# Input projections of both mixers computed part by part, with the product started on the high half of the weights

A Trainium2 kernel in raw Bass, reviewed for correctness before it was run.

## The reference

~~~python
import math
import jax, jax.numpy as jnp
from jax import lax
import numpy as np
D_MODEL = 2048
BATCH = 1
SEQ = 256
DEPTH = 2
DEC_BATCH = 8
DEC_SEQ = 8
PAST_LEN = 2048
PAGE_SIZE = 128
M_HEADS = 8
M_DQK = D_MODEL // (2 * M_HEADS)
M_DV = D_MODEL // M_HEADS
M_CHUNK = 64
GATE_CAP = 15.0
H_DK = 128
H_HEADS = D_MODEL // H_DK
H_DV = D_MODEL // H_HEADS
H_FDIM = H_HEADS * H_DK
H_CHUNK = 32
FF_DIM = -(-8 * D_MODEL // (3 * 256)) * 256
N_MLSTM = (DEPTH + 1) // 2
N_HGRN = DEPTH // 2
M_IN = 2 * M_HEADS * M_DQK + 2 * M_HEADS * M_DV + 2 * M_HEADS
H_IN = 2 * H_FDIM + 2 * H_HEADS * H_DV
EPS = 1e-6
kernel_name = 'hybrid_mlstm_hgrn2_step'
def rms_norm(x, g):
    x32 = x.astype(jnp.float32)
    return x32 * lax.rsqrt(jnp.mean(x32 * x32, axis=-1, keepdims=True) + EPS) * g.astype(jnp.float32)
def to_chunks(a, L):
    B, T = a.shape[:2]
    return a.reshape(B, T // L, L, *a.shape[2:]).swapaxes(0, 1)
def from_chunks(a):
    NC, B, L = a.shape[:3]
    return a.swapaxes(0, 1).reshape(B, NC * L, *a.shape[3:])
def soft_cap(z):
    return GATE_CAP * jnp.tanh(z / GATE_CAP)
def mlstm_mixer(h, C0, n0, m0, w_in, b_gates, head_g, w_out):
    B, T, _ = h.shape
    proj = h @ w_in.astype(jnp.float32)
    s1 = M_HEADS * M_DQK
    s2 = M_HEADS * M_DV
    q, k, v, o, ig, fg = jnp.split(proj, [s1, 2 * s1, 2 * s1 + s2, 2 * s1 + 2 * s2, 2 * s1 + 2 * s2 + M_HEADS], axis=-1)
    q = q.reshape(B, T, M_HEADS, M_DQK)
    k = k.reshape(B, T, M_HEADS, M_DQK) * (M_DQK ** -0.5)
    v = v.reshape(B, T, M_HEADS, M_DV)
    b32 = b_gates.astype(jnp.float32)
    ig = soft_cap(ig + b32[:M_HEADS])
    lf = jax.nn.log_sigmoid(soft_cap(fg + b32[M_HEADS:]))
    L = math.gcd(T, M_CHUNK)
    causal = jnp.tril(jnp.ones((L, L), dtype=bool))
    def body(carry, xs):
        C, n, m = carry
        qc, kc, vc, igc, lfc = xs
        b = jnp.cumsum(lfc, axis=1)
        dlog = b[:, :, None, :] - b[:, None, :, :] + igc[:, None, :, :]
        dlog = jnp.where(causal[None, :, :, None], dlog, -jnp.inf)
        inter = b + m[:, None, :]
        m_t = jnp.maximum(inter, jnp.max(dlog, axis=2))
        w_intra = jnp.exp(dlog - m_t[:, :, None, :])
        w_inter = jnp.exp(inter - m_t)
        s = jnp.einsum('bthc,bjhc->btjh', qc, kc) * w_intra
        num = jnp.einsum('btjh,bjhv->bthv', s, vc) + w_inter[..., None] * jnp.einsum('bthc,bhcv->bthv', qc, C)
        den = jnp.sum(s, axis=2) + w_inter * jnp.einsum('bthc,bhc->bth', qc, n)
        hc = num / jnp.maximum(jnp.abs(den), jnp.exp(-m_t))[..., None]
        b_last = b[:, -1]
        g = b_last[:, None, :] - b + igc
        m_new = jnp.maximum(b_last + m, jnp.max(g, axis=1))
        w = jnp.exp(g - m_new[:, None, :])
        decay = jnp.exp(b_last + m - m_new)
        C_new = decay[..., None, None] * C + jnp.einsum('bjh,bjhc,bjhv->bhcv', w, kc, vc)
        n_new = decay[..., None] * n + jnp.einsum('bjh,bjhc->bhc', w, kc)
        return (C_new, n_new, m_new), hc
    carry0 = (C0.astype(jnp.float32), n0.astype(jnp.float32), m0.astype(jnp.float32))
    (C, n, m), hs = lax.scan(body, carry0, (to_chunks(q, L), to_chunks(k, L), to_chunks(v, L), to_chunks(ig, L), to_chunks(lf, L)))
    hs = rms_norm(from_chunks(hs), head_g.reshape(M_HEADS, M_DV))
    out = (hs.reshape(B, T, M_HEADS * M_DV) * jax.nn.sigmoid(o)) @ w_out.astype(jnp.float32)
    return out, C, n, m
def hgrn2_mixer(h, S0, lb, w_in, gn_g, w_out):
    B, T, _ = h.shape
    proj = h @ w_in.astype(jnp.float32)
    q, fpre, iv, g = jnp.split(proj, [H_FDIM, 2 * H_FDIM, 2 * H_FDIM + H_HEADS * H_DV], axis=-1)
    f = lb + (1.0 - lb) * jax.nn.sigmoid(fpre)
    lf = jnp.log(f).reshape(B, T, H_HEADS, H_DK)
    k = (1.0 - f).reshape(B, T, H_HEADS, H_DK)
    q = q.reshape(B, T, H_HEADS, H_DK) * (H_DK ** -0.5)
    iv = iv.reshape(B, T, H_HEADS, H_DV)
    L = math.gcd(T, H_CHUNK)
    causal = jnp.tril(jnp.ones((L, L), dtype=bool))
    def body(S, xs):
        qc, kc, lfc, ic = xs
        A = jnp.cumsum(lfc, axis=1)
        diff = jnp.where(causal[None, :, :, None, None], A[:, :, None] - A[:, None, :], -jnp.inf)
        wd = jnp.exp(diff)
        s = jnp.einsum('bthc,bjhc,btjhc->btjh', qc, kc, wd)
        oc = jnp.einsum('btjh,bjhv->bthv', s, ic) + jnp.einsum('bthc,bhcv->bthv', qc * jnp.exp(A), S)
        A_last = A[:, -1]
        S_new = jnp.exp(A_last)[..., None] * S + jnp.einsum('bjhc,bjhv->bhcv', kc * jnp.exp(A_last[:, None] - A), ic)
        return S_new, oc
    S, os_ = lax.scan(body, S0.astype(jnp.float32), (to_chunks(q, L), to_chunks(k, L), to_chunks(lf, L), to_chunks(iv, L)))
    o = rms_norm(from_chunks(os_), gn_g.reshape(H_HEADS, H_DV)).reshape(B, T, H_HEADS * H_DV)
    out = (o * jax.nn.silu(g)) @ w_out.astype(jnp.float32)
    return out, S
def swiglu_ffn(h, w_up, w_down):
    a, u = jnp.split(h @ w_up.astype(jnp.float32), 2, axis=-1)
    return (jax.nn.silu(a) * u) @ w_down.astype(jnp.float32)
def trunk(x, mC, mn, mm, hS, norm_mix_g, norm_ffn_g, norm_final_g, mlstm_w_in, mlstm_b_gates,
          mlstm_head_norm_g, mlstm_w_out, hgrn_w_in, hgrn_lower_bounds, hgrn_g_norm_g, hgrn_w_out,
          ffn_w_up, ffn_w_down):
    lb_all = jnp.cumsum(jax.nn.softmax(hgrn_lower_bounds.astype(jnp.float32), axis=0), axis=0)
    lb_all = lb_all - lb_all[0]
    Cs, ns, ms, Ss = [], [], [], []
    for i in range(DEPTH):
        h = rms_norm(x, norm_mix_g[i])
        j = i // 2
        if i % 2 == 0:
            out, C, n, m = mlstm_mixer(h, mC[j], mn[j], mm[j], mlstm_w_in[j], mlstm_b_gates[j],
                                       mlstm_head_norm_g[j], mlstm_w_out[j])
            Cs.append(C); ns.append(n); ms.append(m)
        else:
            out, S = hgrn2_mixer(h, hS[j], lb_all[i], hgrn_w_in[j], hgrn_g_norm_g[j], hgrn_w_out[j])
            Ss.append(S)
        x = x + out.astype(x.dtype)
        x = x + swiglu_ffn(rms_norm(x, norm_ffn_g[i]), ffn_w_up[i], ffn_w_down[i]).astype(x.dtype)
    y = rms_norm(x, norm_final_g).astype(x.dtype)
    return y, jnp.stack(Cs), jnp.stack(ns), jnp.stack(ms), jnp.stack(Ss)
def setup_inputs(seed: int = 0) -> dict:
    key = jax.random.key(seed)
    ks = jax.random.split(key, 24)
    nrm = jax.random.normal
    f32 = jnp.float32
    return {
        'x_prompt': nrm(ks[0], (BATCH, SEQ, D_MODEL), f32),
        'x_sample': nrm(ks[1], (DEC_BATCH, DEC_SEQ, D_MODEL), f32),
        'state_mlstm_C': 0.5 * nrm(ks[2], (N_MLSTM, DEC_BATCH, M_HEADS, M_DQK, M_DV), f32),
        'state_mlstm_n': jnp.abs(nrm(ks[3], (N_MLSTM, DEC_BATCH, M_HEADS, M_DQK), f32)),
        'state_mlstm_m': nrm(ks[4], (N_MLSTM, DEC_BATCH, M_HEADS), f32),
        'state_hgrn_S': 0.5 * nrm(ks[5], (N_HGRN, DEC_BATCH, H_HEADS, H_DK, H_DV), f32),
        'norm_mix_g': 1.0 + 0.02 * nrm(ks[6], (DEPTH, D_MODEL), f32),
        'norm_ffn_g': 1.0 + 0.02 * nrm(ks[7], (DEPTH, D_MODEL), f32),
        'norm_final_g': 1.0 + 0.02 * nrm(ks[8], (D_MODEL,), f32),
        'mlstm_w_in': nrm(ks[9], (N_MLSTM, D_MODEL, M_IN), f32) * D_MODEL ** -0.5,
        'mlstm_b_gates': jnp.concatenate([0.1 * nrm(ks[10], (N_MLSTM, M_HEADS), f32),
                                          3.0 + 3.0 * jax.random.uniform(ks[11], (N_MLSTM, M_HEADS), f32)], axis=-1),
        'mlstm_head_norm_g': 1.0 + 0.02 * nrm(ks[12], (N_MLSTM, M_HEADS * M_DV), f32),
        'mlstm_w_out': nrm(ks[13], (N_MLSTM, M_HEADS * M_DV, D_MODEL), f32) * (M_HEADS * M_DV) ** -0.5,
        'hgrn_w_in': nrm(ks[14], (N_HGRN, D_MODEL, H_IN), f32) * D_MODEL ** -0.5,
        'hgrn_lower_bounds': 0.1 * nrm(ks[15], (DEPTH, H_FDIM), f32),
        'hgrn_g_norm_g': 1.0 + 0.02 * nrm(ks[16], (N_HGRN, H_HEADS * H_DV), f32),
        'hgrn_w_out': nrm(ks[17], (N_HGRN, H_HEADS * H_DV, D_MODEL), f32) * (H_HEADS * H_DV) ** -0.5,
        'ffn_w_up': nrm(ks[18], (DEPTH, D_MODEL, 2 * FF_DIM), f32) * D_MODEL ** -0.5,
        'ffn_w_down': nrm(ks[19], (DEPTH, FF_DIM, D_MODEL), f32) * FF_DIM ** -0.5,
    }
def reference(x_prompt, x_sample, state_mlstm_C, state_mlstm_n, state_mlstm_m, state_hgrn_S,
              norm_mix_g, norm_ffn_g, norm_final_g, mlstm_w_in, mlstm_b_gates, mlstm_head_norm_g,
              mlstm_w_out, hgrn_w_in, hgrn_lower_bounds, hgrn_g_norm_g, hgrn_w_out, ffn_w_up, ffn_w_down):
    B = x_prompt.shape[0]
    zC = jnp.zeros((N_MLSTM, B, M_HEADS, M_DQK, M_DV), jnp.float32)
    zn = jnp.zeros((N_MLSTM, B, M_HEADS, M_DQK), jnp.float32)
    zm = jnp.zeros((N_MLSTM, B, M_HEADS), jnp.float32)
    zS = jnp.zeros((N_HGRN, B, H_HEADS, H_DK, H_DV), jnp.float32)
    y_prompt, C_p, n_p, m_p, S_p = trunk(
        x_prompt, zC, zn, zm, zS, norm_mix_g, norm_ffn_g, norm_final_g, mlstm_w_in, mlstm_b_gates,
        mlstm_head_norm_g, mlstm_w_out, hgrn_w_in, hgrn_lower_bounds, hgrn_g_norm_g, hgrn_w_out,
        ffn_w_up, ffn_w_down)
    y_sample, C_s, n_s, m_s, S_s = trunk(
        x_sample, state_mlstm_C, state_mlstm_n, state_mlstm_m, state_hgrn_S, norm_mix_g, norm_ffn_g,
        norm_final_g, mlstm_w_in, mlstm_b_gates, mlstm_head_norm_g, mlstm_w_out, hgrn_w_in,
        hgrn_lower_bounds, hgrn_g_norm_g, hgrn_w_out, ffn_w_up, ffn_w_down)
    return (y_prompt, y_sample, C_p, n_p, m_p, S_p, C_s, n_s, m_s, S_s)
_drawn_inputs = setup_inputs
def setup_inputs(seed=0):
    import zlib
    import numpy as np
    out = dict(_drawn_inputs(seed))
    spreads = {}
    factors = {'norm_final_g': 8.181,
     'mlstm_head_norm_g': 3.888,
     'hgrn_g_norm_g': 21.439,
     'norm_ffn_g': 2.93}
    for name, (base, spread) in spreads.items():
        noise = np.random.default_rng([zlib.crc32(name.encode()), seed]).standard_normal(out[name].shape)
        drawn = base * np.exp(spread * noise) if base else spread * noise
        out[name] = __import__('jax').numpy.asarray(drawn.astype(out[name].dtype))
    for name, factor in factors.items():
        out[name] = (out[name] * factor).astype(out[name].dtype)
    return out
~~~

## The kernel before

This version passed the check below.

Parts that the change does not touch are left out, as marked.

~~~python
from contextlib import ExitStack
import concourse.bass as bass
from concourse import mybir
P = 128
D = 2048
KT = D // P
TP = 256
NB, TB = 8, 8
TS = NB * TB
T = TP + TS
MH, MDV = 8, 256
HH = 16
FF = 5632
GROUPS = ((0, 16), (16, 16), (32, 12))
EPS = 1e-6
CAP = 15.0
SEG = 64
LEVELS = (32, 16, 8, 4, 2, 1)
QK_SCALE = float(P) ** -0.5
FAR = 1e30
F32 = mybir.dt.float32
F32R = mybir.dt.float32r
I8 = mybir.dt.int8
ALU = mybir.AluOpType
ACT = mybir.ActivationFunctionType
EXP_LN_SET = "natural_log_exp_and_others"
class Phase:
    def __init__(self, name, base, iters, per, k, ring, raw_before, weights, rows, columns, banks=2):
        self.name, self.base, self.iters, self.per, self.k = name, base, iters, per, k
        self.ring, self.raw_before, self.weights, self.rows, self.columns = ring, raw_before, weights, rows, columns
        self.banks = banks
        self.end = base + iters * per
    def landed(self, it, s):
        return self.raw_before[s % self.ring] + it * (self.per // self.ring) + s // self.ring + 1
def plan(w_m_in, w_m_out, w_h_in, w_h_out, w_up, w_down):
    phases, raw = [], [0, 0, 0, 0]
    def add(name, iters, per, k, weights, row0, columns, ring=4, banks=2):
        rows = weights.rearrange("(k p) m -> p k m", p=P)[:, row0:row0 + k, :]
        base = phases[-1].end if phases else 0
        phases.append(Phase(name, base, iters, per, k, ring, list(raw), weights, rows, columns, banks))
        for slot in range(ring):
            raw[slot] += iters * per // ring
    def ffn(layer):
        for g, (first, n) in enumerate(GROUPS):
            add(f"up{layer}{g}", n // 2, 4, KT, w_up[layer], 0,
                [((first + s // 2) * P + (s % 2) * FF, 2 * P) for s in range(4)], banks=4)
            add(f"down{layer}{g}", 4, 4, n, w_down[layer], first, [(s * P, 4 * P) for s in range(4)])
    q, k, v, o = 0, MH * P, 2 * MH * P, 2 * MH * P + MH * MDV
    add("m_in", MH, 6, KT, w_m_in, 0,
# ... lines 50 to 59 left out
def trunk(nc, x_prompt, x_sample, C_in, n_in, m_in, S_in, norm_mix_g, norm_ffn_g, norm_final_g,
# ... lines 61 to 66 left out
    with ExitStack() as ctx:
        ctx.enter_context(nc.allow_non_contiguous_dma(reason="64 stabilisers and 16 biases, one word each"))
        def sb(name, shape, dt=F32):
            return ctx.enter_context(nc.sbuf_tensor(name, shape, dt))
        def sem(name):
            return ctx.enter_context(nc.semaphore(name))
        x = sb("x", [P, KT, T])
        h_hi = sb("h_hi", [P, KT, T], F32R)
        h_lo = sb("h_lo", [P, KT, T], F32R)
        g_hi = sb("g_hi", [P, KT, T], F32R)
        g_lo = sb("g_lo", [P, KT, T], F32R)
        raw = sb("raw", [P, 4, KT * P])
        w_hi = sb("w_hi", [P, 2, KT * P], F32R)
        w_lo = sb("w_lo", [P, 2, KT * P], F32R)
        ident = sb("ident", [P, P])
        ones = sb("ones", [P, P])
# ... lines 83 to 96 left out
        GAIN_MIX, GAIN_FFN, GAIN_FINAL, GAIN_M, GAIN_H = (0, KT), (2 * KT, 3 * KT), 4 * KT, 5 * KT, 6 * KT
        ARENA = 9200
        arena = sb("arena", [P, ARENA])
        class Carve:
            def __init__(self, at=0):
                self.at = at
            def __call__(self, *shape, parts=P):
# ... lines 104 to 108 left out
                self.at += n
                return v.rearrange("p (a b) -> p a b", a=shape[0]) if len(shape) == 2 else v
        NROWS = 2 * T + NB + TS
        R_DECAY, R_INTER, R_EM = T, T + NB, T + NB + TS
# ... lines 113 to 146 left out
        C = raw[:, 3, :].rearrange("p (b v) -> p b v", b=NB)
# ... lines 148 to 158 left out
        S = carve(NB, P)
# ... lines 160 to 171 left out
        bank = [ctx.enter_context(nc.psum_tensor(f"bank{i}", [P, 512], F32)) for i in range(8)]
        MX = bank[2:8]
        raw_landed = [sem(f"raw_landed{i}") for i in range(4)]
        passed = sem("passed")
        hi_done, lo_done = sem("hi_done"), sem("lo_done")
        gemm_done, evac_done = sem("gemm_done"), sem("evac_done")
        X_PARTS = ((0, 4), (4, 10), (10, KT))
        x_landed = [sem(f"x_landed{i}") for i in range(len(X_PARTS))]
# ... lines 180 to 201 left out
        g_p, g_c = [sem(f"g_products{i}") for i in range(3)], [sem(f"g_copied{i}") for i in range(3)]
        g_ikept, g_kkept, g_kseq, g_o, g_sq, g_sum, g_rstd = (sem("g_" + n) for n in ("ikept", "kkept", "kseq", "o", "sq", "sum", "rstd"))
        g_S, g_full, g_hi_done, g_gated = sem("g_S"), sem("g_full"), sem("g_hi_done"), sem("g_gated")
        S_landed, S_stored = sem("S_landed"), sem("S_stored")
        f_a, f_sig_done, f_hidden = sem("f_a"), sem("f_sig_done"), sem("f_hidden")
        y_gained, y_turned, y_kept = sem("y_gained"), sem("y_turned"), sem("y_kept")
        y_scaled_dve, y_scaled_act, y_stored = sem("y_scaled_dve"), sem("y_scaled_act"), sem("y_stored")
        def apart(engine):
            engine.sem_inc(passed, 1)
        def load_tile(sp, ph, it, s):
            n = ph.base + it * ph.per + s
            base, step = ph.columns[s]
            column = base + it * step if isinstance(it, int) else sp.snap(base + it * step)
            freed = n - 3 + 1
            need(sp, lo_done, freed if isinstance(it, int) else sp.snap(freed))
            if not isinstance(it, int):
                apart(sp)
            sp.dma_start(raw[:, s % ph.ring, 0:ph.k * P].rearrange("p (k m) -> p k m", k=ph.k),
                         ph.rows[:, :, bass.ds(column, P)]).then_inc(raw_landed[s % ph.ring], 16)
        def split_high(act, ph, it, s):
            n = ph.base + it * ph.per + s
            act.wait_ge(raw_landed[s % ph.ring], ph.landed(it, s) * 16)
            need(act, gemm_done, n - 1)
            act.activation(w_hi[:, s % 2, 0:ph.k * P], raw[:, s % ph.ring, 0:ph.k * P],
                           ACT.Copy).then_inc(hi_done, 1)
        def split_low(dve, ph, it, s):
            n = ph.base + it * ph.per + s
            dve.wait_ge(hi_done, n + 1)
            dve.tensor_tensor(w_lo[:, s % 2, 0:ph.k * P], raw[:, s % ph.ring, 0:ph.k * P],
                              w_hi[:, s % 2, 0:ph.k * P].bitcast(F32), ALU.subtract).then_inc(lo_done, 1)
        def product_steps(pe, ph, s, ks, hi, lo, before_k=None):
            out = bank[s % ph.banks][:, 0:T]
            for k in ks:
                if before_k:
                    before_k(k)
                tile_hi = w_hi[:, s % 2, k * P:(k + 1) * P]
                tile_lo = w_lo[:, s % 2, k * P:(k + 1) * P]
                pe.matmul(out, tile_hi, hi[:, k, :], start=(k == 0), stop=False)
                pe.matmul(out, tile_hi, lo[:, k, :], start=False, stop=False)
                last = pe.matmul(out, tile_lo, hi[:, k, :], start=False, stop=(k == ph.k - 1))
            return last
        def products(pe, ph, it, s, hi, lo, before_k=None):
            n = ph.base + it * ph.per + s
            pe.wait_ge(lo_done, n + 1)
            product_steps(pe, ph, s, range(ph.k), hi, lo, before_k).then_inc(gemm_done, 1)
        NORM_GAIN = (GAIN_MIX[0], GAIN_FFN[0], GAIN_MIX[1], GAIN_FFN[1], None)
        def x_tile_act(act, r, j, parity):
            act.wait_ge(x_done, r * KT + j + 1)
            apart(act)
            if NORM_GAIN[r] is not None:
                act.activation(h_hi[:, bass.ds(j, 1), :], x[:, bass.ds(j, 1), :], ACT.Copy,
                               scale=gains[:, bass.ds(NORM_GAIN[r] + j, 1)]).then_inc(x_hi_done, 1)
            need(act, sumsq_ready, r * KT + j - 1)
            apart(act)
            act.activation(square[:, parity, :], x[:, bass.ds(j, 1), :], ACT.Square).then_inc(x_sq_done, 1)
        def x_tile_dve(dve, r, j, parity, first):
            if NORM_GAIN[r] is not None:
                dve.wait_ge(x_hi_done, r * KT + j + 1)
                dve.scalar_tensor_tensor(h_lo[:, bass.ds(j, 1), :], x[:, bass.ds(j, 1), :],
                                         gains[:, bass.ds(NORM_GAIN[r] + j, 1)],
                                         h_hi[:, bass.ds(j, 1), :].bitcast(F32),
                                         ALU.mult, ALU.subtract).then_inc(x_lo_done, 1)
            dve.wait_ge(x_sq_done, r * KT + j + 1)
            if first:
                dve.tensor_scalar(sumsq, square[:, parity, :], 1.0, None, ALU.mult).then_inc(sumsq_ready, 1)
            else:
                dve.tensor_tensor(sumsq, sumsq, square[:, parity, :], ALU.add).then_inc(sumsq_ready, 1)
            dve.drain()
            if r == 4:
                need(dve, y_turned, j - 1)
                apart(dve)
                dve.tensor_scalar(y_T[:, parity:parity + 1, :], x[:, bass.ds(j, 1), :],
                                  gains[:, bass.ds(GAIN_FINAL + j, 1)], None, ALU.mult).then_inc(y_gained, 1)
        def norm_pe(pe, r):
            pe.wait_ge(sumsq_ready, (r + 1) * KT)
            pe.matmul(MX[5][:, 0:T], ones[:, :], sumsq, start=True, stop=True).then_inc(sum_done, 1)
        def norm_act(act, r, evacuated):
            act.preload_act_table_set(EXP_LN_SET)
            need(act, evac_done, evacuated)
            act.wait_ge(sum_done, r + 1)
            act.activation(rstd[:, :], MX[5][:, 0:T], ACT.Ln, scale=1.0 / D, bias=eps_col[:, :])
            act.drain()
            act.activation(rstd[:, :], rstd[:, :], ACT.Exp, scale=-0.5).then_inc(rstd_ready, 1)
        M_IN, M_OUT, H_IN, H_OUT = by_name["m_in"], by_name["m_out"], by_name["h_in"], by_name["h_out"]
        def halves(v, l):
            v = v.rearrange("p (n h r) -> p n h r", h=2, r=l)
            return v[:, :, 0, :], v[:, :, 1, :]
        def level_width(l):
            return T if 2 * l <= TB else TP
        block = ctx.enter_context(nc.Block())
        @block.sync
        def _(sp):
# ... lines 294 to 299 left out
            for ph in phases:
                for s in range(ph.per):
                    if ph is M_OUT and s == 3:
                        sp.wait_ge(C_stored, MH * 32)
                    load_tile(sp, ph, 0, s)
                if ph.iters > 1:
                    with sp.Fori(1, ph.iters) as it:
                        for s in range(ph.per):
                            load_tile(sp, ph, it, s)
            for part in range(2):
                c = slice(part * D // 2, (part + 1) * D // 2)
                for b, (dst, n) in enumerate(((y_prompt[0, 0:P, :], P), (y_prompt[0, P:TP, :], P),
                                              (y_sample.rearrange("a b d -> (a b) d"), TS))):
                    if b == 1:
                        sp.wait_ge(y_scaled_act, part + 1)
                    else:
                        sp.wait_ge(y_scaled_dve, 2 * part + (1 if b == 0 else 2))
                    sp.dma_start(dst[:, c], y_tok[0:n, b, c]).then_inc(y_stored, 16)
            sp.wait_ge(y_stored, 96)
        @block.gpsimd
        def _(pool):
# ... lines 321 to 372 left out
            for v, blocks, n, l in levels:
                outer = [[0, blocks]] if blocks > 1 else []
                pool.affine_select(out=v, in_=v, pattern=outer + [[-2 * l, n], [0, l]], compare_op=ALU.is_ge,
                                   fill=0.0, base=0, channel_multiplier=1)
# ... lines 377 to 381 left out
            for v, blocks, n, l in levels:
                outer = [[0, blocks]] if blocks > 1 else []
                last = pool.affine_select(out=v, in_=v, pattern=outer + [[2 * l, n], [0, l]], compare_op=ALU.is_ge,
                                          fill=0.0, base=l - 1, channel_multiplier=-1)
# ... lines 386 to 405 left out
            pool.wait_ge(n_stored, 32)
            pool.wait_ge(evac_done, H_IN.base + 1)
            pool.dma_start(S, S_src[0]).then_inc(S_landed, 16)
            def store_S(h):
# ... lines 410 to 421 left out
        def _(act):
# ... lines 423 to 429 left out
            for j in range(KT):
                x_tile_act(act, 0, j, j % 2)
                if j == 0:
                    act.wait_ge(wg_landed, 16)
                    act.wait_ge(wg_zero, 2)
                    wide = w_hi[:, 1, :].rearrange("p (k m) -> p k m", k=KT)
                    act.activation(wide[:, :, 0:MH], wg_raw[:, :, 0:MH], ACT.Copy)
                    act.activation(wide[:, :, 32:32 + MH], wg_raw[:, :, MH:], ACT.Copy).then_inc(wg_hi_ready, 1)
            act.wait_ge(consts_ready, 1)
            def gate_rows():
# ... lines 440 to 449 left out
                act.activation(bound_cols[:, 0:2, :], bound_cols[:, 0:2, :], ACT.Exp).then_inc(lb_exp, 1)
                split_high(act, M_IN, 0, 2)
                act.wait_ge(gates_summed, 1)
                act.activation(rows8[:, R_EM:R_EM + T], row_m[0:MH], ACT.Exp, scale=-1.0)
# ... lines 454 to 473 left out
            def m6(h):
                act.wait_ge(m_num, h + 1)
                act.activation(den, MX[1][:, 0:T], ACT.Abs).then_inc(m_abs, 1)
                act.wait_ge(evac_done, M_IN.base + 6 * h + 6)
                act.activation(oT, oT, ACT.Sigmoid).then_inc(m_sig, 1)
                act.wait_ge(m_hs, h + 1)
# ... lines 480 to 486 left out
            def m_body(it, before):
                for s in range(6):
                    if not (s in (1, 2) and isinstance(it, int)):
                        split_high(act, M_IN, it, s)
                    if s == 0 and isinstance(it, int):
                        act.wait_ge(gates_done, 1)
                        split_high(act, M_IN, it, 1)
                        norm_act(act, 0, 0)
                        gate_rows()
# ... lines 496 to 506 left out
            def keep_y(j, parity):
                act.wait_ge(y_turned, j + 1)
                apart(act)
                tile = MX[parity]
                at = j * P if isinstance(j, int) else act.snap(j * P)
                act.activation(y_tok[:, 0:2, bass.ds(at, P)], tile[:, 0:TP].rearrange("p (b c) -> p b c", b=2), ACT.Copy)
                act.activation(y_tok[0:TS, 2:3, bass.ds(at, P)],
# ... lines 514 to 568 left out
            def h2(h):
                act.wait_ge(evac_done, H_IN.base + 4 * h + 2)
                act.activation(hf, hf, ACT.Sigmoid)
                act.activation(hg_sig, hg, ACT.Sigmoid).then_inc(g_fsig, 1)
# ... lines 573 to 655 left out
        def _(dve):
            dve.memset(w_hi[:, 1, :].bitcast(F32), 0.0).then_inc(wg_zero, 1)
            dve.memset(w_lo[:, 1, :].bitcast(F32), 0.0).then_inc(wg_zero, 1)
            dve.wait_ge(cols_turned, 1)
            dve.tensor_copy(gains[:, :], bank[2][:, 0:7 * KT]).then_inc(cols_kept, 1)
            dve.drain()
            for j in range(KT + 1):
                if j < KT:
                    dve.wait_ge(x_turned, j + 1)
                    dve.tensor_copy(x[:, j, :], bank[j % 2][:, 0:T]).then_inc(x_done, 1)
                if j > 0:
                    x_tile_dve(dve, 0, j - 1, (j - 1) % 2, j == 1)
# ... lines 668 to 674 left out
            def gate_rows():
# ... lines 676 to 710 left out
                M = rows8[:, 0:T]
# ... lines 712 to 749 left out
            def m_evac(h, s):
                out, scale = ((kT, QK_SCALE), (vT[:, 0, :], None), (vT[:, 1, :], None), (qT, None),
                              (oT[:, 0, :], None), (oT[:, 1, :], None))[s]
                dve.wait_ge(gemm_done, M_IN.base + 6 * h + s + 1)
                evac_scaled(M_IN, None, out, scale, b=s % 2).then_inc(evac_done, 1)
            def head_col(v, h):
                return v[:, bass.ds(h, 1)]
# ... lines 757 to 860 left out
            def x_evac(ph, r, it, s):
                j = it * 4 + s
                dve.wait_ge(gemm_done, ph.base + j + 1)
                add = dve.tensor_tensor(x[:, bass.ds(j, 1), :], x[:, bass.ds(j, 1), :],
                                        bank[s % ph.banks][:, 0:T].rearrange("p (a t) -> p a t", a=1), ALU.add)
# ... lines 866 to 885 left out
            def ffn(layer, r_in, previous):
                for g, (first, n) in enumerate(GROUPS):
                    up, down = by_name[f"up{layer}{g}"], by_name[f"down{layer}{g}"]
                    pairs = layer * (FF // P) + first
                    def evac(it, s):
                        u, pair = s // 2, it * 2 + s // 2
                        dve.wait_ge(gemm_done, up.base + it * 4 + s + 1)
                        if s % 2 == 0:
                            evac_scaled(up, None, fa[:, u, :], b=s).then_inc(evac_done, 1)
# ... lines 895 to 907 left out
                    for s in range(4):
                        split_low(dve, up, 0, s)
                        if s == 0:
                            x_evac(previous, r_in if g == 0 else None, 3, 3)
                        else:
                            if g == 0 and s == 1:
                                dve.wait_ge(rstd_ready, r_in + 1)
                            evac(0, s - 1)
                    with dve.Fori(1, up.iters) as it:
                        for s in range(4):
                            split_low(dve, up, it, s)
                            evac(it if s else it - 1, s - 1 if s else 3)
                    x_phase(down, r_in + 1 if g == len(GROUPS) - 1 else None, {0: lambda: evac(up.iters - 1, 3)})
                    previous = down
            def m_end0():
# ... lines 923 to 931 left out
            def h_evac(h, s):
                out, scale = ((hf, None), (hg, None), (hq, QK_SCALE), (hi_T, None))[s]
                dve.wait_ge(gemm_done, H_IN.base + 4 * h + s + 1)
                evac_scaled(H_IN, None, out, scale, b=s % 2).then_inc(evac_done, 1)
            def segment_ends(v, w):
                v = v.rearrange("p (n w) -> p n w", w=w)
                return v, v[:, :, w - 1:w].to_broadcast(tuple(v.shape))
            def pair_diffs(h, i):
                for u in range(2):
                    l = LEVELS[2 * i + u]
                    w = level_width(l)
                    A = hA[:, 0:w].rearrange("p (n r) -> p n r", r=2 * l)
# ... lines 944 to 946 left out
            def pair_factors(h, i):
                dve.wait_ge(g_pairexp[i], h + 1)
                for u in range(2):
                    l = LEVELS[2 * i + u]
                    w = level_width(l)
                    first, second = halves(pair[:, u, 0:w], l)
                    dve.tensor_tensor(first, first, halves(hk[:, 0:w], l)[0], ALU.mult)
                    last = dve.tensor_tensor(second, second, halves(hq[:, 0:w], l)[1], ALU.mult)
                last.then_inc(g_pair[i], 1)
            def take_level(li, mx):
                l = LEVELS[li] if li < len(LEVELS) else 1
                w = level_width(l)
                dve.drain()
# ... lines 960 to 1049 left out
            def h_body(it, one_back, two_back):
                for s in range(4):
                    split_low(dve, H_IN, it, s)
                    if s:
                        h_evac_late = s - 1
# ... lines 1055 to 1058 left out
                    elif one_back is not None:
                        h_evac(one_back, 3)
                    else:
                        x_evac(by_name["down02"], 2, 3, 3)
                    h_tail(s, one_back, two_back)
# ... lines 1064 to 1090 left out
        def _(pe):
            pe.wait_ge(ones_ready, 1)
            behind = 3
            for j in range(KT + behind):
                if j < KT:
# ... lines 1096 to 1099 left out
                    for b, n in enumerate((P, P, TS)):
                        last = pe.transpose(bank[j % 2][:, b * P:b * P + n], x_tok[0:n, b, j * P:(j + 1) * P], ident[0:n, 0:n])
                    last.then_inc(x_turned, 1)
                if j == 0:
                    pe.wait_ge(gains_landed, 80)
                    pe.transpose(bank[2][:, 0:7 * KT], vec_rows, ident[0:7 * KT, 0:7 * KT]).then_inc(cols_turned, 1)
                k = j - behind
                if k < 0:
# ... lines 1108 to 1111 left out
                pe.wait_ge(x_lo_done, k + 1)
                hi, lo = w_hi[:, 1, k * P:(k + 1) * P], w_lo[:, 1, k * P:(k + 1) * P]
                pe.matmul(MX[0][:, 0:T], hi, h_hi[:, k, :], start=(k == 0), stop=False)
                pe.matmul(MX[0][:, 0:T], hi, h_lo[:, k, :], start=False, stop=False)
                last = pe.matmul(MX[0][:, 0:T], lo, h_hi[:, k, :], start=False, stop=(k == KT - 1))
            last.then_inc(gates_done, 1)
            norm_pe(pe, 0)
            pe.wait_ge(vectors_landed, 80)
            pe.transpose(bank[3][:, 0:2 * KT], bound_rows, ident[0:2 * KT, 0:2 * KT])
            pe.transpose(bank[3][:, 2 * KT:2 * KT + TS], n_rows, ident[0:TS, 0:TS]).then_inc(cols_turned, 1)
            def rows_to_columns():
                pe.wait_ge(gates_exp, 1)
# ... lines 1124 to 1132 left out
            def m1(h):
# ... lines 1134 to 1136 left out
                pe.matmul(MX[1][:, 0:T], ones[0:MH, :], row_of_head[:, R_EM:], start=True, stop=True)
                pe.wait_ge(evac_done, M_IN.base + 6 * h + 1)
                turn(2, kT).then_inc(m_turned, 1)
            def m3(h):
                pe.wait_ge(m_kept, h + 1)
                pe.wait_ge(evac_done, M_IN.base + 6 * h + 3)
                turn(2, vT[:, 0, :])
                turn(3, vT[:, 1, :]).then_inc(m_vturned, 1)
            def m4(h):
                pe.wait_ge(m_expo, h + 1)
                pe.wait_ge(evac_done, M_IN.base + 6 * h + 4)
                pe.matmul(MX[0][:, 0:TP], kT[:, 0:P], qT[:, 0:TP], start=True, stop=True)
                pe.matmul(MX[0][:, TP:TP + P], kT[:, P:TP], qT[:, P:TP], start=True, stop=True)
                pe.matmul(MX[0][0:TS, TP + P:TP + P + TS], kT[:, TP:T], qT[:, TP:T], start=True, stop=True).then_inc(m_scores, 1)
            def causal(out, left, start):
                pe.matmul(out[:, 0:TP], left(0, P), att[:, 0:TP], start=start, stop=True, skip_group_check=True)
                pe.matmul(out[:, P:TP], left(1, P), att[:, TP:TP + P], start=False, stop=True, skip_group_check=True)
                return pe.matmul(out[:, TP:T], left(2, TS), att[0:TS, TP + P:], start=False, stop=True, skip_group_check=True)
            def new_C(mx, b0):
                for i in range(2):
                    last = pe.matmul(MX[mx][:, i * MDV:(i + 1) * MDV], wk_seq[0:TS, b0 + i, :], v_tok[0:TS, 2, :],
                                     start=True, stop=True)
                return last
            def old_states(h, k):
                if k == 6:
                    pe.wait_ge(m_qw, h + 1)
                    pe.wait_ge(m_vkept, h + 1)
                    pe.wait_ge(C_landed, 16 * (h + 1))
                b = k - 6
                if 0 <= b < NB:
                    for i in range(2):
                        pe.matmul(MX[2 + i][:, TP + b * TB:TP + (b + 1) * TB], C[:, b, i * P:(i + 1) * P],
                                  qw[:, b * TB:(b + 1) * TB], start=(b == 0), stop=True, skip_group_check=True)
            def m5(h):
                pe.wait_ge(m_att, h + 1)
                causal(MX[1], lambda blk, p: ones[0:p, :], True)
                pe.matmul(MX[1][:, TP:T], ones[:, :], qn, start=False, stop=True, skip_group_check=True)
                for i in range(2):
                    last = causal(MX[2 + i], lambda blk, p: v_tok[0:p, blk, i * P:(i + 1) * P], False)
                last.then_inc(m_num, 1)
                need(pe, m_C2, h)
                pe.wait_ge(m_wk, h + 1)
                for b in range(2):
                    pe.matmul(MX[4][:, 0:MDV], wk[:, b, :], v_tok[:, b, :], start=(b == 0), stop=(b == 1))
                for b in range(2):
                    pe.matmul(MX[4][:, MDV:MDV + 1], wk[:, b, :], ones[:, 0:1], start=(b == 0), stop=(b == 1))
                pe.matmul(MX[4][:, MDV + 8:MDV + 8 + NB], wk[0:TS, 2, :], seq_mask[:, :], start=True, stop=True)
                new_C(5, 0).then_inc(m_new0, 1)
            def m6(h):
                pe.wait_ge(m_sq, h + 1)
                for i in range(2):
                    last = pe.matmul(MX[1][:, 0:T], ones[:, :], vT[:, i, :], start=(i == 0), stop=(i == 1))
                last.then_inc(m_sum, 1)
                pe.wait_ge(m_C0, h + 1)
                new_C(4, 2)
                new_C(5, 4).then_inc(m_new1, 1)
            def m7(h):
                pe.wait_ge(m_C1, h + 1)
                new_C(4, 6).then_inc(m_new2, 1)
            def m_body(it, before):
                for s in range(6):
                    if s == 2 and isinstance(it, int):
                        pe.wait_ge(evac_done, 1)
                    products(pe, M_IN, it, s, h_hi, h_lo, (lambda k: old_states(it, k)) if s == 5 else None)
                    if s == 1 and isinstance(it, int):
                        rows_to_columns()
                    if s == 0 and before is not None:
                        m6(before)
                    if s == 1 and before is not None:
                        m7(before)
                    if s in (1, 3, 4, 5):
                        {1: m1, 3: m3, 4: m4, 5: m5}[s](it)
            m_body(0, None)
            with pe.Fori(1, MH) as it:
                m_body(it, it - 1)
            def turn_y(j, parity):
                pe.wait_ge(y_gained, j + 1)
                need(pe, y_kept, j - 1)
                for b, n in enumerate((P, P, TS)):
                    last = pe.transpose(MX[parity][0:n, b * P:(b + 1) * P], y_T[:, parity, b * P:b * P + n], ident[:, :])
                last.then_inc(y_turned, 1)
            def x_phase(ph, before_k, first_tile=0):
                def between(it, s):
                    if ph is phases[-1]:
                        return lambda k: turn_y(it * 4 + s - 1, (s - 1) % 2) if k == 8 else None
                for s in range(first_tile, 4):
                    products(pe, ph, 0, s, g_hi, g_lo, before_k if s == 0 else between(0, s))
                    if ph is M_OUT and s == 0:
                        m7(MH - 1)
                with pe.Fori(1, ph.iters) as it:
                    for s in range(4):
                        products(pe, ph, it, s, g_hi, g_lo, between(it, s))
            def ffn(layer, r_in):
                for g, (first, n) in enumerate(GROUPS):
                    up, down = by_name[f"up{layer}{g}"], by_name[f"down{layer}{g}"]
                    def x_ready(k):
                        pe.wait_ge(x_lo_done, r_in * KT + k + 1)
                    for s in range(4):
                        products(pe, up, 0, s, h_hi, h_lo, x_ready if g == 0 and s == 0 else None)
                        if g == 0 and s == 0:
                            norm_pe(pe, r_in)
                    with pe.Fori(1, up.iters) as it:
                        for s in range(4):
                            products(pe, up, it, s, h_hi, h_lo)
                    hidden = layer * (FF // P) + first
                    x_phase(down, lambda k: pe.wait_ge(f_hidden, hidden + k + 1))
            def mixer_rest(k):
                if k == KT - 2:
                    m6(MH - 1)
# ... lines 1246 to 1260 left out
            def h4(h):
                pe.wait_ge(evac_done, H_IN.base + 4 * h + 4)
                turn(0, hi_T)
                pe.wait_ge(g_factors, h + 1)
# ... lines 1265 to 1281 left out
                    pe.wait_ge(S_landed, 16 * (h + 1))
                b = k - 4
                if 0 <= b < NB:
                    c = slice(TP + b * TB, TP + (b + 1) * TB)
                    pe.matmul(MX[5][:, c], S[:, b, :], q0[:, c], start=(b == 0), stop=True, skip_group_check=True)
            def h7(h):
                pe.wait_ge(g_kseq, h + 1)
                out = MX[5]
                pe.matmul(out[:, 0:P], i_tok[:, 0, :], scores[:, 0:P], start=False, stop=True, skip_group_check=True)
                pe.matmul(out[:, P:TP], i_tok[:, 1, :], scores[:, P:TP], start=False, stop=True, skip_group_check=True)
                pe.matmul(out[:, P:TP], i_tok[:, 0, :], scores_far, start=False, stop=True, skip_group_check=True)
                pe.matmul(out[:, TP:T], i_tok[0:TS, 2, :], scores[0:TS, TP:T], start=False, stop=True, skip_group_check=True)
                for b in range(2):
                    pe.matmul(MX[4][:, 0:P], hk_tok[:, b, :], i_tok[:, b, :], start=(b == 0), stop=(b == 1))
                for b in range(NB):
                    last = pe.matmul(MX[(0, 2)[b // 4]][:, b % 4 * P:(b % 4 + 1) * P], hk_seq[0:TS, b, :], i_tok[0:TS, 2, :],
                                     start=True, stop=True)
                last.then_inc(g_o, 1)
            def h8(h):
                pe.wait_ge(g_sq, h + 1)
                pe.wait_ge(g_S, h + 1)
                pe.matmul(MX[4][:, 0:T], ones[:, :], h_sq, start=True, stop=True).then_inc(g_sum, 1)
            def h_tail(slot, one_back, two_back):
                if slot == 0:
                    if two_back is not None:
                        h8(two_back)
                    if one_back is not None:
                        h4(one_back)
                if slot == 1 and one_back is not None:
                    if two_back is not None:
                        pe.wait_ge(g_rstd, two_back + 1)
                    h5(one_back)
                if slot == 2 and one_back is not None:
                    h6(one_back)
                if slot == 3 and one_back is not None:
                    h7(one_back)
            def h_body(it, one_back, two_back):
                for s in range(4):
                    def between(k):
                        if s == 0 and one_back is None:
                            pe.wait_ge(x_lo_done, 2 * KT + k + 1)
                        if s == 3 and one_back is not None:
                            if k == 4 and two_back is not None:
                                pe.wait_ge(g_full, two_back + 1)
                            old_S(one_back, k)
                    products(pe, H_IN, it, s, h_hi, h_lo, between)
                    if s == 0 and one_back is None:
                        norm_pe(pe, 2)
                    h_tail(s, one_back, two_back)
            pe.wait_ge(masks_ready, 1)
            h_body(0, None, None)
            h_body(1, 0, None)
            with pe.Fori(2, HH) as it:
                h_body(it, it - 1, it - 2)
            def last_heads(tile, k):
                at = (tile, k)
                if at == (0, 0):
                    h8(HH - 2)
                    h4(HH - 1)
                if at == (0, 8):
                    pe.wait_ge(g_rstd, HH - 1)
                    h5(HH - 1)
                if at == (1, 2):
                    h6(HH - 1)
                    pe.wait_ge(g_full, HH - 1)
                if tile == 1:
                    old_S(HH - 1, k)
            for s in range(2):
                pe.wait_ge(lo_done, H_OUT.base + s + 1)
                if s == 1:
                    pe.wait_ge(evac_done, H_OUT.base)
                product_steps(pe, H_OUT, s, range(KT - 2), g_hi, g_lo, lambda k: last_heads(s, k))
            h7(HH - 1)
            h8(HH - 1)
            pe.wait_ge(g_gated, HH)
            for s in range(2):
                product_steps(pe, H_OUT, s, range(KT - 2, KT), g_hi, g_lo).then_inc(gemm_done, 1)
            x_phase(H_OUT, None, 2)
            ffn(1, 3)
            turn_y(KT - 1, 1)
            pe.wait_ge(sumsq_ready, 5 * KT)
            for b, n in enumerate((P, P, TS)):
                last = pe.matmul(MX[4][0:n, b:b + 1], sumsq[:, b * P:b * P + n], ones[:, 0:1], start=True, stop=True)
            last.then_inc(sum_done, 1)
_INS = ["x_prompt", "x_sample", "state_mlstm_C", "state_mlstm_n", "state_mlstm_m", "state_hgrn_S", "norm_mix_g",
        "norm_ffn_g", "norm_final_g", "mlstm_w_in", "mlstm_b_gates", "mlstm_head_norm_g", "mlstm_w_out", "hgrn_w_in",
        "hgrn_lower_bounds", "hgrn_g_norm_g", "hgrn_w_out", "ffn_w_up", "ffn_w_down"]
_OUTS = [(1, TP, D), (NB, TB, D), (1, 1, MH, P, MDV), (1, 1, MH, P), (1, 1, MH), (1, 1, HH, P, P),
         (1, NB, MH, P, MDV), (1, NB, MH, P), (1, NB, MH), (1, NB, HH, P, P)]
def kernel(**inputs):
    import numpy as _np
    import concourse.bacc as _bacc
    from concourse import mybir as _mybir
    from concourse.bass_utils import run_bass_kernel_spmd as _run
    nc = _bacc.Bacc("TRN2", target_bir_lowering=False, num_devices=1)
    arrays, args = {}, []
    for name in _INS:
        a = _np.ascontiguousarray(inputs[name])
        arrays[f"in_{name}_dram"] = a
        args.append(nc.dram_tensor(f"in_{name}_dram", a.shape, _mybir.dt.from_np(a.dtype), kind="ExternalInput").ap())
    for i, shape in enumerate(_OUTS):
        args.append(nc.dram_tensor(f"out_{i}_dram", shape, F32, kind="ExternalOutput").ap())
# ... lines 1384 to 1387 left out
~~~

## The change

Each fp32 weight tile is split into a high part, made by the scalar engine, and a low part, made by the vector engine, and a product needs three passes. The change starts the two passes that use only the high weights as soon as `hi_done` shows that part ready, and waits for `lo_done` only before the third pass. This lets the tensor engine work while the vector engine, which is busy in the mixer phases, is still making the low part. It applies to every tile of the mLSTM input projection and to every tile of the HGRN2 input projection except the first.

~~~diff
--- before.py
+++ after.py
@@ -243,8 +243,22 @@
         def products(pe, ph, it, s, hi, lo, before_k=None):
             n = ph.base + it * ph.per + s
             pe.wait_ge(lo_done, n + 1)
             product_steps(pe, ph, s, range(ph.k), hi, lo, before_k).then_inc(gemm_done, 1)
+        def products_by_part(pe, ph, it, s, hi, lo, before_k=None):
+            n = ph.base + it * ph.per + s
+            out = bank[s % ph.banks][:, 0:T]
+            pe.wait_ge(hi_done, n + 1)
+            for k in range(ph.k):
+                pe.matmul(out, w_hi[:, s % 2, k * P:(k + 1) * P], hi[:, k, :], start=(k == 0), stop=False)
+            for k in range(ph.k):
+                if before_k:
+                    before_k(k)
+                pe.matmul(out, w_hi[:, s % 2, k * P:(k + 1) * P], lo[:, k, :], start=False, stop=False)
+            pe.wait_ge(lo_done, n + 1)
+            for k in range(ph.k):
+                last = pe.matmul(out, w_lo[:, s % 2, k * P:(k + 1) * P], hi[:, k, :], start=False, stop=(k == ph.k - 1))
+            last.then_inc(gemm_done, 1)
         NORM_GAIN = (GAIN_MIX[0], GAIN_FFN[0], GAIN_MIX[1], GAIN_FFN[1], None)
         def x_tile_act(act, r, j, parity):
             act.wait_ge(x_done, r * KT + j + 1)
             apart(act)
@@ -1196,9 +1210,9 @@
             def m_body(it, before):
                 for s in range(6):
                     if s == 2 and isinstance(it, int):
                         pe.wait_ge(evac_done, 1)
-                    products(pe, M_IN, it, s, h_hi, h_lo, (lambda k: old_states(it, k)) if s == 5 else None)
+                    products_by_part(pe, M_IN, it, s, h_hi, h_lo, (lambda k: old_states(it, k)) if s == 5 else None)
                     if s == 1 and isinstance(it, int):
                         rows_to_columns()
                     if s == 0 and before is not None:
                         m6(before)
@@ -1323,9 +1337,10 @@
                         if s == 3 and one_back is not None:
                             if k == 4 and two_back is not None:
                                 pe.wait_ge(g_full, two_back + 1)
                             old_S(one_back, k)
-                    products(pe, H_IN, it, s, h_hi, h_lo, between)
+                    first = s == 0 and one_back is None
+                    (products if first else products_by_part)(pe, H_IN, it, s, h_hi, h_lo, between)
                     if s == 0 and one_back is None:
                         norm_pe(pe, 2)
                     h_tail(s, one_back, two_back)
             pe.wait_ge(masks_ready, 1)
~~~

## The check

The check is the build for the chip, then a run in the instruction-level simulator with its race detector on. The run must end, and the outputs must be finite and agree with the reference within bounds. The ways it can end:

A. it passes
B. a data race: two accesses to the same memory (SBUF, PSUM or DRAM) that nothing orders, a PSUM bank conflict among them
C. a semaphore race: a wait that different increments can meet, or an increment or clear that is not ordered with a wait and can change what the wait sees
D. deadlock or hang: instructions wait on each other for ever, whether the build finds the cycle, the simulator stops, or the run times out
E. NaN or inf turns up in an output or on the way
F. wrong values: finite, but they differ from the reference by more than the check allows
G. a read of memory that was never written or still holds another tile's data, or an access out of bounds
H. the build refuses the kernel: no space, an operand or instruction that the hardware rules do not allow, or a check of the builder such as low-precision accumulation
I. the chip stops the program with an error

## The review, before the run

**What the moved wait used to order.** `products` opened with `pe.wait_ge(lo_done, n + 1)`. That protected `w_lo`, and through the vector engine's program order it also protected the output bank. In `h_body` the vector engine runs `split_low(n)`, then the evacuation of tile n-1. So `split_low(n)` comes after the evacuation of tile n-2, and tile n-2 sits in the same bank, because `bank[s % ph.banks]` has two banks here. The new function opens with `pe.wait_ge(hi_done, n + 1)` and immediately writes that bank with `start=(k == 0)`.

**Does `hi_done` carry the same order?** `split_high(n)` waits for two things.
- `need(act, gemm_done, n - 1)` says that the product of tile n-2 is finished, not that it has been read out.
- `raw_landed` leads back to the load's `lo_done >= n-2`. That is `split_low(n-3)`, which covers evacuations only up to n-5.

The evacuation of n-2 waits for the same `gemm_done >= n-1`, so it and `split_high(n)` are released together. The order must therefore come from other waits.

**mLSTM, bank by bank** (tile s needs tile s-2 evacuated):
- s=1: `m6(before)` waits for `m_sq`. The scalar engine's `m6` reaches its later steps only after `evac_done` 6h+6. Safe.
- s=2: `m1` waits for 6h+1. Safe.
- s=4: `m3` waits for 6h+3. Safe.
- s=5: `m4` waits for 6h+4. Safe.
- s=0: depends on where `m_att` is posted; probably covered.
- s=3: needs 6h+2. `m1` gives only 6h+1, and the tensor engine has no step after s=2. The `lo_done` wait inside tile 2 proves `split_low(2)`, which comes before the evacuation of tile 1. Open, unless the scalar engine's unshown slot-2 work waits on the vector engine.

**HGRN2, first head.** This is the clearest case, because `h_tail` on the tensor engine does nothing when `one_back` is None. With base B:
- Tile B+0 is written to `bank[0]` by the old `products`.
- Tile B+1 waits midway for `lo_done >= B+2`. The vector engine posts that before `h_evac(0, 0)`.
- Tile B+2 waits for `hi_done >= B+3`, which needs `gemm_done >= B+1`. It then overwrites `bank[0]`.

Nothing shown makes the read of `bank[0]` by `h_evac(0, 0)` precede that matmul. The scalar engine's `h2` waits for `evac_done` 4h+2, but by its name and data it follows `split_high` of s=2. It would protect s=3, not s=2. For later heads, `h4` protects s=1 through 4h+4.

**Timing.** The evacuation covers 320 columns, roughly half a microsecond. `split_high` covers 2048 elements, close to two. The values will probably be right, but that is luck rather than ordering. The Trainium skill's PSUM page says that a tensor-engine write and a vector-engine read of one bank and quadrant together are a collision, with no arbitration.

**Checked and safe.**
- `w_hi` and `w_lo` reuse: `gemm_done` is still incremented by the last matmul, and `split_high(n+2)` waits for it.
- `w_lo` read: the third pass follows `lo_done >= n+1`.
- Counts: one `gemm_done` per tile, and `hi_done` is cumulative like `lo_done`.
- `h_hi` and `h_lo`: complete before M_IN, since the gate products wait for every `x_lo_done`. The first H_IN tile keeps `products` with its per-k wait.
- First H_IN s=1 on `bank[1]`: the x evacuation of `down02` is covered by the `x_lo_done` waits.
- `old_states` and `old_S`: now run before the `lo_done` wait, but keep explicit waits (`m_qw`, `m_vkept`, `C_landed`, `g_full`, `S_landed`).
- Deadlock: the waits are only reordered before the same increment.
- Accumulation: `start` on the first matmul and `stop` on the last; only the summation order differs.

Least trust: `pe.wait_ge(hi_done, n + 1)` as the sole guard on a two-bank output.

A 16%, B 76%, C 2%, D 2%, E 0.5%, F 2%, G 0.5%, H 0.5%, I 0.5%

Forecast: B

## The result

The version failed with a data race.

~~~text
PsumBankConflict: PSUM bank conflict (core 0): PE WRITE(bank0) and the earlier DVE READ(bank0) both use PSUM bank 0, partitions 0-31, and nothing orders them: the earlier instruction is DVE instruction #1023 and engine PE is only synchronized with DVE instructions through #1022. Two engines may not access one 2048-byte PSUM bank within the same 32-partition quadrant at the same time, reads included and whether or not their bytes overlap (here partitions 0-127 on DVE and 0-127 on PE): the bank is one single-ported RAM per partition and the hardware does not arbitrate. On trn2 the NEFF runs to completion and NRT reports TRAINIUM_NC_ERROR_TYPE_PSUM_COLLISION (NRT_EXEC_COMPLETED_WITH_ERR, code 1004), a colliding read can return corrupted data and a colliding Activation or DVE write is mostly dropped; measured for every pairing of a PE write, an Activation read or write and a DVE read or write in one block, clean across quadrants and across banks. Order the two with a semaphore wait, or put them on different banks. (neuron-cc's scheduler fences such pairs, in a pass concourse does not run; Tile serializes the accesses to each PSUM bank.)
Prior Instruction I-4234 : DVE TensorTensor wait:S[gemm_done]>=201 out=[dt.float32@arena_set:[[9200, 128], [1, 320]]] in=[dt.float32@bank0_set:[[512, 128], [1, 320]], dt.float32@rstd_set:[[320, 128], [1, 320]]] op=AluOpType.mult  update:S[evac_done]++1
Current Instruction I-9319 :  PE Matmult wait:S[hi_done]>=203 out=[dt.float32@bank0_set:[[512, 128], [1, 320]]] in=[dt.float32r@h_hi_set:[[5120, 128], [1, 320]], dt.float32r@w_hi_set:[[4096, 128], [1, 128]]] start_tensor_calc=True stop_tensor_calc=False tile_size=(128, 128) tile_position=(0, 0) 
~~~

## The repair

A later version passed the same check. Against the failing version:

~~~diff
--- before.py
+++ after.py
@@ -241,18 +241,19 @@
                 last = pe.matmul(out, tile_lo, hi[:, k, :], start=False, stop=(k == ph.k - 1))
             return last
         def products(pe, ph, it, s, hi, lo, before_k=None):
             n = ph.base + it * ph.per + s
             pe.wait_ge(lo_done, n + 1)
             product_steps(pe, ph, s, range(ph.k), hi, lo, before_k).then_inc(gemm_done, 1)
         def products_by_part(pe, ph, it, s, hi, lo, before_k=None):
             n = ph.base + it * ph.per + s
             out = bank[s % ph.banks][:, 0:T]
+            need(pe, evac_done, n - 1)
             pe.wait_ge(hi_done, n + 1)
             for k in range(ph.k):
                 pe.matmul(out, w_hi[:, s % 2, k * P:(k + 1) * P], hi[:, k, :], start=(k == 0), stop=False)
             for k in range(ph.k):
                 if before_k:
                     before_k(k)
                 pe.matmul(out, w_hi[:, s % 2, k * P:(k + 1) * P], lo[:, k, :], start=False, stop=False)
             pe.wait_ge(lo_done, n + 1)
             for k in range(ph.k):
~~~

## Why

**The lines.** Before the change, every call of `products` began with `pe.wait_ge(lo_done, n + 1)`, and every tile of M_IN and H_IN went through `products`. That wait did two jobs. It said that the low weights of tile n were ready. It also said that the vector engine had got past everything in front of `split_low(n)`.

In `h_body` the vector engine runs `split_low(dve, H_IN, it, s)` first in each slot and evacuates tile s-1 later in that slot. So `split_low(n)` stands after the evacuation of tile n-2. H_IN has two output banks (`bank[s % ph.banks]`), so tile n-2 is the earlier tenant of tile n's bank. The old wait therefore ordered that read before the new write.

`products_by_part` writes the bank after only `pe.wait_ge(hi_done, n + 1)`, and moves the `lo_done` wait to just before the third pass. `split_high(n)` posts `hi_done` after `need(act, gemm_done, n - 1)`. That says tile n-2 was computed, not that it was read out.

**The numbers.** M_IN has 8 × 6 = 48 tiles and M_OUT 16. The three `up` groups of one layer have 32, 32 and 24, and its three `down` groups 16 each. The sum is 200, so with the phases in that order `H_IN.base` is 200.

- The prior instruction waits `gemm_done>=201`. By `H_IN.base + 4 * h + s + 1` that is h = 0, s = 0: the read of tile 200 from `bank0`, which multiplies by `rstd` and raises `evac_done`.
- The current instruction waits `hi_done>=203`, so n = 202. That is slot s = 2 of the first head, again on `bank0`, with `start_tensor_calc=True`.

Before tile 202 the tensor engine's last wait on the vector engine is the one inside tile 201, `lo_done >= 202`. `split_low` of tile 201 posts it, and the evacuation of tile 200 follows that instruction. This fits "only synchronized with DVE instructions through #1022" with the read as #1023. The numbering itself is not tied to `split_low` by anything printed. In this head `h_tail` gives the tensor engine no other wait, because `one_back` is None.

**The repair.** The added line is `need(pe, evac_done, n - 1)`. The evacuation of tile 200 raises `evac_done` to 201, and tile 202 now waits for 201 before its first matmul. The wait is on the completion of the very read in the message, so it removes the collision and does not merely hide it. It covers both banks, all later heads and M_IN as well. The evacuation of n-2 itself waits for `gemm_done >= n-1`, which counts products that the tensor engine has already issued. That no cycle arises through the lines left out is shown by the later version, which passed.

**Not involved.** The order of the three passes, the `start` and `stop` flags, the waits inside `old_states` and `old_S`, and the choice `products if first else products_by_part` stay as they were in the repaired version.

**Not settled.** The tool names one conflict. Whether M_IN slot 3 or H_IN slot 3 was also open depends on lines that are left out. That M_IN comes earlier and was not named suggests that other waits cover it. Whether the values would have differed was not run.

## On a chip

The fault is real on a chip: the Trainium skill's PSUM page says that a matmul write and a vector read of one bank and quadrant at the same time are not arbitrated, end with status 1004 and can return wrong data. Whether they would overlap in practice is not shown. After `lo_done` reaches 202 the tensor engine still has at least the 16 third-pass matmuls of tile 201 to issue while the vector engine goes on towards its read, so the code leaves a margin that may hide the fault but nothing that guarantees it.

## The review in hindsight

The review was right on the letter, the bank and the pair of tiles. The deciding step was to ask what else `lo_done` ordered besides `w_lo`, and then to follow the first head, where `h_tail` does nothing: "Nothing shown makes the read of `bank[0]` by `h_evac(0, 0)` precede that matmul." With a base of 200, its B+0 and B+2 are tiles 200 and 202 of the message.

One supporting step is loose. It says of the evacuation that "it and `split_high(n)` are released together", and sets half a microsecond against two. On the vector engine `split_low(n-1)` stands in front of that evacuation, so the two need not start together. The margin the code shows is another one: the third pass of tile n-1 on the tensor engine, which follows the `lo_done` posted just before the evacuation. The verdict does not rest on this.

## What to carry to other kernels

When a wait is moved later or replaced by an earlier signal, list everything it ordered through the signalling engine's program order, not only the buffer it is named after. For each output PSUM bank, find the wait that proves the previous tenant was read out; a signal that the previous product finished is not that proof. Check it on the first trip of a software pipeline too, where the steps that usually carry extra waits are absent.
